# A change to a kernel

A Trainium2 kernel in raw Bass. Each change is traced through the code before it is run; then its result is given, and at the end why.

## The inputs

From the reference program:

~~~python
D_MODEL = 1024
BATCH = 1
SEQ = 1024
DEPTH = 1
CHUNK = 64
GDN_HEADS = 4
GDN_DK = 128
GDN_DV = 128
GDN_QK = GDN_HEADS * GDN_DK
GDN_VW = GDN_HEADS * GDN_DV
CONV_K = 4
FX_HEADS = 8
FX_DH = 64
FX_W = FX_HEADS * FX_DH
Q_BLOCK = 128
PEER_HEADS = 8
PEER_NKEYS = 128
PEER_DKEY = 256
PEER_TOPK = 16
PEER_NEXPERTS = PEER_NKEYS * PEER_NKEYS
PEER_TOKEN_BLOCK = 128
DEEPNORM_ALPHA = (2.0 * DEPTH) ** 0.25
DEEPNORM_BETA = (8.0 * DEPTH) ** -0.25
IN_SIZES = (GDN_QK, GDN_QK, GDN_VW, GDN_VW, GDN_HEADS, GDN_HEADS, FX_W, FX_W, FX_W, FX_HEADS, D_MODEL, D_MODEL)
IN_WIDTH = sum(IN_SIZES)
IN_VALUE_SEGMENTS = (2, 8)
kernel_name = 'hybrid_gdn_fox_peer_deepnorm'
_drawn_inputs = setup_inputs
def setup_inputs(seed: int = 0) -> dict:
    key = jax.random.key(seed)
    ks = jax.random.split(key, 20)
    f32 = jnp.float32
    L = DEPTH
    beta = DEEPNORM_BETA
    col_scale = np.ones((IN_WIDTH,), np.float32)
    off = np.cumsum((0,) + IN_SIZES)
    for seg in IN_VALUE_SEGMENTS:
        col_scale[off[seg]:off[seg + 1]] = beta
    nrm = jax.random.normal
    x = nrm(ks[0], (BATCH, SEQ, D_MODEL), f32)
    w_in = nrm(ks[1], (L, D_MODEL, IN_WIDTH), f32) * (D_MODEL ** -0.5) * jnp.asarray(col_scale)
    gdn_conv_w = nrm(ks[2], (L, CONV_K, 2 * GDN_QK + GDN_VW), f32) * (CONV_K ** -0.5)
    gdn_a_log = jnp.log(jax.random.uniform(ks[3], (L, GDN_HEADS), f32, 1.0, 16.0))
    dt = jnp.exp(jax.random.uniform(ks[4], (L, GDN_HEADS), f32, math.log(1e-3), math.log(1e-1)))
    gdn_dt_bias = dt + jnp.log(-jnp.expm1(-dt))
    gdn_norm_w = 1.0 + 0.02 * nrm(ks[5], (L, GDN_DV), f32)
    fox_f_bias = 2.0 + 0.1 * nrm(ks[6], (L, FX_HEADS), f32)
    w_out_gdn = nrm(ks[7], (L, GDN_VW, D_MODEL), f32) * (GDN_VW ** -0.5) * beta
    w_out_fox = nrm(ks[8], (L, FX_W, D_MODEL), f32) * (FX_W ** -0.5) * beta
    w_o = nrm(ks[9], (L, D_MODEL, D_MODEL), f32) * (D_MODEL ** -0.5) * beta
    ln1_g = 1.0 + 0.02 * nrm(ks[10], (L, D_MODEL), f32)
    ln1_b = 0.02 * nrm(ks[11], (L, D_MODEL), f32)
    peer_wq = nrm(ks[12], (L, D_MODEL, PEER_HEADS * PEER_DKEY), f32) * (D_MODEL ** -0.5)
    peer_keys = nrm(ks[13], (L, PEER_HEADS, 2, PEER_NKEYS, PEER_DKEY // 2), f32) * ((PEER_DKEY // 2) ** -0.5)
    peer_u = nrm(ks[14], (L, PEER_NEXPERTS, D_MODEL), f32) * (D_MODEL ** -0.5)
    peer_v = nrm(ks[15], (L, PEER_NEXPERTS, D_MODEL), f32) * beta
    ln2_g = 1.0 + 0.02 * nrm(ks[16], (L, D_MODEL), f32)
    ln2_b = 0.02 * nrm(ks[17], (L, D_MODEL), f32)
    return {'x': x, 'w_in': w_in, 'gdn_conv_w': gdn_conv_w, 'gdn_a_log': gdn_a_log, 'gdn_dt_bias': gdn_dt_bias, 'gdn_norm_w': gdn_norm_w, 'fox_f_bias': fox_f_bias, 'w_out_gdn': w_out_gdn, 'w_out_fox': w_out_fox, 'w_o': w_o, 'ln1_g': ln1_g, 'ln1_b': ln1_b, 'peer_wq': peer_wq, 'peer_keys': peer_keys, 'peer_u': peer_u, 'peer_v': peer_v, 'ln2_g': ln2_g, 'ln2_b': ln2_b}
def setup_inputs(seed=0):
    import zlib
    import numpy as np
    out = dict(_drawn_inputs(seed))
    spreads = {}
    factors = {'gdn_norm_w': 4.391, 'fox_f_bias': 35.928, 'ln2_g': 8.16, 'ln2_b': 8.214}
    for name, (base, spread) in spreads.items():
        noise = np.random.default_rng([zlib.crc32(name.encode()), seed]).standard_normal(out[name].shape)
        drawn = base * np.exp(spread * noise) if base else spread * noise
        out[name] = __import__('jax').numpy.asarray(drawn.astype(out[name].dtype))
    for name, factor in factors.items():
        out[name] = (out[name] * factor).astype(out[name].dtype)
    return out
~~~

## The kernel

This version passes the check below. Parts that the changes do not touch are left out, as marked.

~~~python
import concourse.bass as bass
from concourse import mybir
from contextlib import ExitStack
F32 = mybir.dt.float32
U32 = mybir.dt.uint32
ALU = mybir.AluOpType
ACT = mybir.ActivationFunctionType
AX = mybir.AxisListType
D = 1024
SEQ = 1024
P = 128
KB = D // P
T = 256
NB = SEQ // T
TT = T // P
NT = SEQ // P
GH = 4
FH = 8
# ... lines 19 to 24 left out
ROWS = 96
BETA0, FOX0 = 32, 64
LEVELS = 6
MA = (FH // 2) * 2 * TT
ARENA = 16070
NR = 15
LAG = 8
PROJECT = ([("sm", 0)] + [("conv", c) for c in range(13)] + [("z", 0), ("z", 1), ("rT", 0)]
           + [("fqk", c) for c in range(8)] + [("fv", 0), ("fv", 1)])
DELTA = [u for c in range(TT) for u in
         [("prod", c)] + [("lev", LEVELS * c + l) for l in range(LEVELS)] + [("wu", c), ("ws", c), ("o", c), ("og", c)]]
ATTEND = [("att", m) for m in range(MA + 1)] + [("ot", 0)]
MERGE = [("mix", i) for i in range(8)] + [("wo", i) for i in range(2 * TT)] + [("ln", tt) for tt in range(TT)]
CHOOSE = [u for i in range(PH) for u in (("top", 2 * i), ("top", 2 * i + 1), ("cand", i), ("sel", i))] + [("idx", 0)]
def order():
    early = [("sm", 0)] + [("conv", c) for c in range(13)] + [("rT", 0)]
    beside = [u for u in PROJECT if u not in early] + ATTEND[:-1]
    units = [(kind, 0, i) for kind, i in early]
    done = 0
    for n, (kind, i) in enumerate(DELTA):
        units.append((kind, 0, i))
# ... lines 46 to 51 stand in the diff
            units += [(kind, b, i) for kind, i in DELTA + ATTEND + MERGE]
        after = PROJECT if b + 1 < NB else []
        done = 0
        for n, (kind, i) in enumerate(CHOOSE):
            units.append((kind, b, i))
            upto = min(len(after), max(0, (n - 1) * len(after) // (len(CHOOSE) - 4)))
            units += [(k, b + 1, j) for k, j in after[done:upto]]
            done = max(done, upto)
        assert done == len(after)
    return units
UNITS = order()
SHARE = {"sm": 8.0, "conv": 3.5, "z": 5.0, "rT": 1.5, "fqk": 3.5, "fv": 5.0, "prod": 18.0, "lev": 5.0, "wu": 4.0,
         "ws": 3.0, "o": 4.0, "og": 8.0, "att": 4.0, "ot": 4.0, "mix": 9.0, "wo": 6.0, "ln": 9.0,
         "top": 3.5, "cand": 6.5, "sel": 6.5, "idx": 3.0}
def share(kind, b):
    return SHARE[kind] * (1.0 + 0.7 * b if kind == "att" else 1.0)
def pace():
    first = UNITS.index(("idx", 0, 0))
    last = UNITS.index(("idx", NB - 1, 0))
    total = sum(share(kind, b) for kind, b, i in UNITS[first + 1:last + 1])
    dots, toks = [0], [0]
    ready, run, lately = 0, 0.0, 0
    for n, (kind, b, i) in enumerate(UNITS):
        if kind == "sel":
# ... lines 76 to 80 left out
        else:
            run += share(kind, b)
# ... lines 83 to 97 left out
    fetch = []
    for n in range(NT):
        stored = UNITS.index(("sel", n // TT, 0)) + 1
        late = next(s for s in range(len(dots)) if dots[s] >= P * (n - 1) + 64) if n else 0
        fetch.append(max(stored, late))
    for n in range(NT):
        assert begun[n] > dotted[n] and (n == 0 or begun[n] > summed[n - 1])
        assert n < 3 or fetch[n] >= summed[n - 3] + 2
        assert fetch[n] <= next(s for s in range(len(dots)) if dots[s] > P * n)
# ... lines 107 to 117 left out
    return dots, toks, dotted, begun, summed, fetch, upos, vpos
DOTS, TOKS, DOTTED, BEGUN, SUMMED, FETCH, UPOS, VPOS = pace()
U_AT, V_AT = {p: k for k, p in enumerate(UPOS)}, {p: k for k, p in enumerate(VPOS)}
PITEMS = ([("sm", 0)] + [("qkv", c) for c in range(12)] + [("z", q) for q in range(4)]
          + [("fqk", c) for c in range(8)] + [("fv", q) for q in range(4)])
def home(name, n):
    if name == "pq":
# ... lines 125 to 135 stand in the diff
    return value
LOADS = item_loads()
def build(nc, x, xT, w_qkv, w_z, w_sm, w_fqk, w_fv, w_mix, w_out, w_pq, conv_w, bias96, alog96,
          norm_w, ln, eu, ev, out):
    ctx = ExitStack()
    with ctx:
# ... lines 142 to 147 left out
        def dram(name, *shape):
            return nc.dram_tensor(name, list(shape), F32, kind="Internal").ap()
        B = [ctx.enter_context(nc.psum_tensor(f"bank{i}", [P, 512], F32)) for i in range(8)]
        BY = B[6:8]
# ... lines 152 to 159 left out
        levmask = sb("levmask", [P, LEVELS + 1, P])
# ... lines 161 to 171 left out
        wslot = sb("wslot", [P, 2, 4096])
# ... lines 173 to 175 left out
        ring = sb("ring", [P, NR, D])
# ... lines 177 to 198 left out
        oTg = r.take(GH, T)
# ... lines 200 to 207 left out
        sm = [r.take(T, rows=ROWS) for _ in range(6)]
# ... lines 209 to 221 left out
        cand = Region(r.at).take(TT, 256)
# ... lines 223 to 236 left out
        kd, kbg, vb, vn, u, wT = kn, kbT, vt, qn, Tm, Pm
        o, og, osq = DTs, kbT, vt
# ... lines 239 to 253 left out
        xTs0, Osb0, oTf0 = (ring[:, 2 * k:2 * k + n, :] for k, n in ((0, 2), (1, 1), (2, 1)))
        xTs0 = xTs0.rearrange("p a (k t) -> p (a k) t", t=T)
        Osb0 = Osb0.rearrange("p a (k t) -> p (a k) t", t=512)
        oTf0 = oTf0.rearrange("p a (k t) -> p (a k) t", t=T)
        fkst0, kh0 = ring[:, 5, 0:512], ring[:, 5, 512:1024]
        fvs0_, cB0 = ring[:, 6, :], ring[:, 7, 0:512]
        vh0, sx0 = ring[:, 7, 512:1024], ring[:, 8, 0:512]
        pT0, cBd0 = ring[:, 8, 512:768], ring[:, 8, 768:1024]
# ... lines 262 to 267 stand in the diff
        Osb, kh, vh, cB = ([a] + [v] * (NB - 1) for a, v in ((Osb0, Osb_), (kh0, kh_), (vh0, vh_), (cB0, cB_)))
        sx, pT, cBd, oTf = ([a] + [v] * (NB - 1) for a, v in ((sx0, sx_), (pT0, pT_), (cBd0, cBd_), (oTf0, oTf_)))
        PN, PF = [BY] + [B[4:6]] * (NB - 1), [BY] + [B[2:4]] * (NB - 1)
        SB = [[BY[0:1], BY[0:1]]] + [[B[0:2], B[2:4]]] * (NB - 1)
        TB = [BY[1:2]] + [B[4:6]] * (NB - 1)
# ... lines 273 to 279 left out
        sg = r.take(2, 2, T)
        mt = r.take(2, T)
# ... lines 282 to 289 left out
        g = {k: sem("g_" + k) for k in (
            "sq", "ssum", "norm", "qk", "diff", "exps", "prod", "scaled", "kbg", "x0", "t0p",
            "t0", "ms", "lp", "lpe", "lt", "lx", "wu", "wte", "ws", "vn", "o", "S",
            "osq", "ss", "rt", "og", "ogt", "oT")}
# ... lines 294 to 296 left out
        s_T, s_Te, s_O, s_Oe = sem("s_T"), sem("s_Te"), sem("s_O"), sem("s_Oe")
        s_OT, s_OTe = sem("s_OT"), sem("s_OTe")
        s_ga, s_gb2, s_sga, s_sg, s_yb, s_mix = (sems(n) for n in ("s_ga", "s_gb2", "s_sga", "s_sg", "s_yb", "s_mix"))
# ... lines 300 to 303 left out
        s_row, s_dot, s_vq = sems("s_row", NR), sem("s_dot"), sem("s_vq")
        s_gel, s_wm, s_wT, s_w32, s_yev = (sem(n) for n in ("s_gel", "s_wm", "s_wT", "s_w32", "s_yev"))
        s_yv, s_ys, s_y, s_out, s_h = sem("s_yv"), sem("s_ys"), sem("s_y"), sems("s_out", 3), sems("s_hc", 3)
        block = ctx.enter_context(nc.Block())
        def flat(v):
# ... lines 309 to 315 stand in the diff
            return PB * b + MIXED[kind] + i
        @block.sync
        def _(sp):
            for dst, src in ((cw[:, :, :], conv_w), (bias_c[:, :], bias96), (alog_c[:, :], alog96),
                             (normB[:, :], norm_w.to_broadcast([P, P]))):
                sp.dma_start(dst, src).then_inc(s_cst, 16)
            for k in range(2):
                sp.dma_start(ln2B[:, k, :], ln[2 + k:3 + k, :].to_broadcast([P, D])).then_inc(s_cst, 16)
# ... lines 324 to 330 stand in the diff
                dst = weights(name, n) if name != "sm" else weights(name, n)[:, 0:KB * ROWS]
                sp.dma_start(dst.rearrange("p (k c) -> p k c", k=src.shape[1]), src).then_inc(s_w[half][q], 16)
            def fetch_xT(b):
                sp.dma_start(xTs[b], xT[:, b * T:(b + 1) * T].rearrange("(k p) t -> p k t", p=P)).then_inc(s_xT, 16)
            def next_items(b, first, n):
                for item in range(first + 4, first + 4 + n):
                    if item < len(PITEMS):
                        fetch(*PITEMS[item])
            def sm_(b, i):
                sp.wait_ge(s_proj, projected(b, "sm", 0))
                next_items(b, 0, 1)
            def conv(b, c):
# ... lines 343 to 348 stand in the diff
            def z(b, i):
                sp.wait_ge(s_proj, projected(b, "z", i))
                next_items(b, 13 + 2 * i, 2)
            def fqk(b, c):
                sp.wait_ge(s_proj, projected(b, "fqk", c))
                next_items(b, 17 + c, 1)
            def gates(tile):
                for dst, r0 in ((gB, 0), (bB, BETA0)):
                    for h in range(GH):
                        sp.dma_start(dst[:, h, :], d_rows[r0 + h:r0 + h + 1, tile * P:(tile + 1) * P]
                                     .to_broadcast([P, P])).then_inc(s_gb, 16)
            def rT(b, i):
                sp.wait_ge(s_rowst, 16 * (b + 1))
# ... lines 362 to 369 stand in the diff
                    sp.wait_ge(s_proj, PB * (b + 1))
                    fetch("mix", 1)
            def wu(b, c):
                if c + 1 < TT:
                    sp.wait_ge(g["wu"], TT * b + c + 1)
                    gates(TT * b + c + 1)
            def head(b, i):
                W, par = T * (b + 1), i % 2
                sp.dma_start(kh[b][:, par, 0:W], d_fk[i, :, 0:W]).then_inc(s_att[par], 16)
                sp.dma_start(vh[b][:, par, 0:W // P, :], d_fv[0:W, i * P:(i + 1) * P]
                             .rearrange("(k p) d -> p k d", p=P)).then_inc(s_att[par], 16)
            def forget(b, i, j):
                W, row = T * (b + 1), FOX0 + 2 * i + j
                sp.dma_start(cB[b][:, j, 0:W], d_rows[row:row + 1, 0:W].to_broadcast([P, W])).then_inc(s_cb[j], 16)
            def att(b, m):
                i, mm = m // 4, m % 4
                if m == 0:
                    if b:
                        sp.wait_ge(g["oT"], TT * (b + 1))
                    for j in range(2):
                        sp.wait_ge(s_fkst[j], 16 * 2 * (b + 1))
                    sp.wait_ge(s_fvst, 32 * (b + 1))
                    head(b, 0)
                    for j in range(2):
                        forget(b, 0, j)
                    if b:
                        sp.dma_start(xTm[b], xT[:, b * T:(b + 1) * T].rearrange("(k p) t -> p k t", p=P)
# ... lines 397 to 403 stand in the diff
                if mm % 2 and i + 1 < FH // 2:
                    sp.wait_ge(s_sc[1], (MA // 2) * b + m // 2 + 1)
                    forget(b, i + 1, mm // 2)
            def ot(b, i):
                sp.wait_ge(s_Oe, MA * (b + 1))
                sp.wait_ge(g["oT"], TT * (b + 1))
                sp.dma_start(h1, x[b * T:(b + 1) * T, :].rearrange("(t p) d -> p t d", p=P)).then_inc(s_xn, 16)
                for k in range(2):
                    sp.dma_start(ln1B[:, k, :], ln[k:k + 1, :].to_broadcast([P, D])).then_inc(s_xn, 16)
                if b + 1 < NB:
# ... lines 414 to 420 stand in the diff
            def wo(b, i):
                nh, tt = divmod(i, TT)
                if tt == TT - 1:
                    sp.wait_ge(s_nat, 2 * TT * b + i + 1)
                    if nh == 0:
                        for n in range(3):
                            fetch("pq", n)
                    elif b + 1 < NB:
                        for item in range(4):
                            fetch(*PITEMS[item])
            def ln_(b, tt):
                if tt == TT - 1:
                    sp.wait_ge(s_h1, TT * (b + 1))
                    sp.dma_start(d_h1[b * T:(b + 1) * T, :].rearrange("(t p) d -> p t d", p=P), h1).then_inc(s_h1st, 16)
            def scored(b, i):
                sp.wait_ge(s_scr, PH * b + i + 1)
                for n in (2 * i + 3, 2 * i + 4):
                    if n < 2 * PH:
                        fetch("pq", n)
            def top(b, n):
                if n == 0:
                    scored(b, 0)
            def sel(b, i):
                if i + 1 < PH:
                    scored(b, i + 1)
# ... lines 446 to 453 stand in the diff
            for n in range(3):
                sp.wait_ge(s_out[n], 16 * len(range(n, NT, 3)))
        @block.gpsimd
        def _(pool):
            pool.memset(ones[:, :], 1.0)
# ... lines 459 to 474 left out
            for l in range(LEVELS + 1):
# ... lines 476 to 489 left out
            def place_free(p):
                if p - NR in U_AT:
                    pool.wait_ge(s_dot, U_AT[p - NR] + 1)
                elif p - NR in V_AT:
                    pool.wait_ge(s_vq, V_AT[p - NR] // 4 + 1)
            def gather_u(k):
                n, c = divmod(k, SEL)
# ... lines 497 to 499 left out
                pool.indirect_dma_start(
                    out=ring[:, UPOS[k] % NR, :], out_offset=None, in_=eu,
# ... lines 502 to 504 left out
            def gather_v(k):
                n, i = divmod(k, P)
# ... lines 507 to 510 left out
                pool.indirect_dma_start(
                    out=ring[:, VPOS[k] % NR, :], out_offset=None, in_=ev,
# ... lines 513 to 522 left out
        def _(act):
            act.wait_ge(s_const, 1)
            act.wait_ge(s_cst, 16 * 6)
            act.activation(alog_c[:, :], alog_c[:, :], ACT.Exp).then_inc(s_cst2, 1)
            def experts(s):
                for n in range(NT):
# ... lines 529 to 536 left out
                    if s == BEGUN[n]:
                        act.wait_ge(s_wT, n + 1)
                        act.activation(wide32[:, :].rearrange("p (j r) -> p j r", j=4)[:, :, 0:1024:33],
                                       BY[0][:, 0:P].rearrange("p (j m) -> p j m", j=4), ACT.Copy).then_inc(s_w32, 1)
# ... lines 541 to 546 left out
            def sm_(b, i):
                act.wait_ge(s_smE, b + 1)
                act.activation(sm[2], sm[1], ACT.Exp, scale=-1.0)
                act.activation(sm[5], sm[0], ACT.Exp, scale=-1.0).then_inc(s_smX, 1)
                act.wait_ge(s_smU, b + 1)
                act.activation(sm[4], sm[3], ACT.Ln).then_inc(s_smL, 1)
            def conv(b, c):
# ... lines 554 to 558 left out
                if c < 12:
                    act.wait_ge(s_proj, projected(b, "conv", c))
# ... lines 561 to 565 left out
            def conv_on_pe(b, c):
                ci = 12 * (b - 1) + c
                if c < 12:
                    r = c % 2
                    act.wait_ge(s_proj, projected(b, "conv", c))
# ... lines 571 to 580 left out
                if c < 12:
                    act.wait_ge(s_cv, ci)
                    for k in range(4):
                        last = act.activation(diag[:, k, :], ident[:, :], ACT.Copy, scale=cw[:, c, k:k + 1])
# ... lines 585 to 590 left out
            def rT(b, i):
# ... lines 592 to 594 left out
            def fqk(b, c):
                i = c // 2
                act.wait_ge(s_proj, projected(b, "fqk", c))
                if c % 2 == 0:
                    act.activation(fqS[:, i, :], PF[b][0][:, 0:T], ACT.Copy, scale=FD ** -0.5).then_inc(s_fev[0], 1)
# ... lines 600 to 613 left out
            def prod(b, c):
# ... lines 615 to 619 left out
                act.activation(nr, nr, ACT.Exp, scale=-0.5).then_inc(g["norm"], 1)
                act.wait_ge(g["diff"], n + 1)
                act.activation(egB, gB, ACT.Exp)
                act.activation(DT, DT, ACT.Exp)
                act.activation(gd, gd, ACT.Exp)
                act.activation(egc, colS[:, 0:GH], ACT.Exp)
                act.activation(vt, qkvS[:, 8:12, c * P:(c + 1) * P], ACT.Copy).then_inc(g["exps"], 1)
            def lev(b, cl):
                c, l = divmod(cl, LEVELS)
                n = TT * b + c
                if l == 0:
                    act.wait_ge(g["prod"], n + 1)
                    for h in range(GH):
                        act.activation(kd[:, h, :], B[2][:, h * P:(h + 1) * P], ACT.Copy, scale=gd[:, h:h + 1])
                        last = act.activation(vb[:, h, :], B[3][:, h * P:(h + 1) * P], ACT.Copy,
                                              scale=colS[:, BETA0 + h:BETA0 + h + 1])
                    last.then_inc(g["scaled"], 1)
                    act.wait_ge(g["t0p"], n + 1)
                    act.activation(flat(Tm), B[1][:, :], ACT.Copy).then_inc(g["t0"], 1)
                act.wait_ge(g["lp"], n * LEVELS + l + 1)
                act.activation(flat(Pm), B[4][:, :], ACT.Copy).then_inc(g["lpe"], 1)
            def wu(b, c):
                act.wait_ge(g["wu"], TT * b + c + 1)
                act.activation(flat(wT), B[1][:, :], ACT.Copy).then_inc(g["wte"], 1)
            def o_(b, c):
# ... lines 645 to 648 left out
            def og_(b, c):
# ... lines 650 to 653 left out
                act.activation(oTg[:, :, c * P:(c + 1) * P],
                               B[0][:, :].rearrange("p (a b) -> p a b", a=GH), ACT.Copy).then_inc(g["oT"], 1)
            def att(b, m):
                if m < MA:
                    r, w = m % 2, (TT * b + m % TT + 1) * P
                    act.wait_ge(s_sc[r], (MA // 2) * b + m // 2 + 1)
                    act.activation(sx[b][:, r, 0:w], sx[b][:, r, 0:w], ACT.Exp, bias=nm[:, r:r + 1],
                                   accum_out=rsum[:, r:r + 1]).then_inc(s_ex[r], 1)
                if m:
                    nk = TT * b + (m - 1) % TT + 1
                    act.wait_ge(s_T, MA * b + m)
                    act.wait_ge(s_O, MA * b + m - 1)
                    for k0 in range(0, nk, 4):
                        k1 = min(nk, k0 + 4)
                        last = act.activation(flat(pT[b][:, k0:k1, :]), TB[b][k0 // 4][:, 0:(k1 - k0) * P], ACT.Copy)
                    last.then_inc(s_Te, 1)
            def ot(b, i):
                for tt in range(TT):
# ... lines 672 to 678 stand in the diff
                act.activation(sg[:, j, 0, :], B[3 * j][:, 0:T], ACT.Sigmoid).then_inc(s_sga[j], 1)
                act.wait_ge(s_gb2[j], done + 1)
                act.activation(sg[:, j, 1, :], B[3 * j + 2][:, 0:T], ACT.Sigmoid).then_inc(s_sg[j], 1)
            def ln_(b, tt):
                act.wait_ge(s_var, TT * b + tt + 1)
# ... lines 684 to 697 left out
            def top(b, n):
# ... lines 699 to 701 left out
            def cand_(b, i):
                if i + 1 < PH:
                    queries(PH * b + i + 1)
            def sel(b, i):
                it = PH * b + i
                act.wait_ge(s_gx, it + 1)
                act.activation(bv, bv, ACT.Exp).then_inc(s_gxe, 1)
                if i + 1 < PH:
                    scores(it + 1)
            def idx(b, i):
                act.wait_ge(s_iT, b + 1)
                if b >= 2:
                    act.wait_ge(s_vq, (P // 4) * TT * (b - 1))
# ... lines 715 to 721 stand in the diff
                    work[kind](b, i)
                experts(s + 1)
            for s in range(len(UNITS) + 1, len(DOTS)):
                experts(s)
        @block.vector
        def _(dve):
# ... lines 728 to 742 left out
            def moments(v, stats, mean_var):
# ... lines 744 to 748 left out
                return dve.tensor_scalar(mean_var[:, 1:2], mean_var[:, 1:2], 1e-5, None, ALU.add)
            def normed(v, gb, mean_var):
                dve.reciprocal(mean_var[:, 1:2], mean_var[:, 1:2])
# ... lines 752 to 756 left out
                return dve.tensor_tensor(v, v, gb[:, 1, :], ALU.add)
            def experts(s):
                for n in range(NT):
# ... lines 760 to 763 left out
                    if s == SUMMED[n] + 1:
                        dve.wait_ge(s_vq, (P // 4) * (n + 1))
                        for k in range(2):
                            last = dve.scalar_tensor_tensor(y[:, k * 512:(k + 1) * 512], y[:, k * 512:(k + 1) * 512],
                                                            ALPHA, BY[k][:, :], ALU.mult, ALU.add)
# ... lines 769 to 775 left out
                for k in range(DOTS[s - 1], DOTS[s]):
                    n, c = divmod(k, SEL)
# ... lines 778 to 782 left out
                    row = ring[:, p % NR, :]
                    dve.tensor_tensor_reduce(
                        out=row, in0=row, in1=h_cur[:, n % 3, :], scale=1.0, scalar=0.0,
                        op0=ALU.mult, op1=ALU.add, accum_out=dots[:, n % 2, c:c + 1]).then_inc(s_dot, 1)
            def sm_(b, i):
                dve.wait_ge(s_proj, projected(b, "sm", 0))
                dve.wait_ge(s_rowst, 16 * b)
                V, A, E, U, L, XS = sm
                dve.tensor_scalar(V, B[4][0:ROWS, 0:T], bias_c[:, :], None, ALU.add)
# ... lines 792 to 795 left out
                dve.tensor_scalar(U, E, 1.0, None, ALU.add).then_inc(s_smU, 1)
                dve.drain()
                dve.tensor_scalar(A, U, -1.0, None, ALU.add)
# ... lines 799 to 804 left out
                dve.reciprocal(A, A)
# ... lines 806 to 825 left out
                dve.tensor_tensor_scan(rows[FOX0:FOX0 + FH, :], onesr[FOX0:FOX0 + FH, :], U[FOX0:FOX0 + FH, :],
                                       fcarry[FOX0:FOX0 + FH, :], ALU.mult, ALU.add).then_inc(s_rows, 1)
                dve.drain()
                dve.tensor_copy(fcarry[FOX0:FOX0 + FH, :], rows[FOX0:FOX0 + FH, T - 1:T])
            def conv(b, c):
# ... lines 831 to 845 left out
            def prod(b, c):
# ... lines 847 to 878 left out
            def lev(b, cl):
                c, l = divmod(cl, LEVELS)
                n = TT * b + c
                dve.drain()
                if l == 0:
                    dve.wait_ge(g["prod"], n + 1)
# ... lines 885 to 893 left out
                    dve.wait_ge(g["scaled"], n + 1)
                    for h in range(GH):
                        last = dve.tensor_scalar(kbg[:, h, :], B[2][:, h * P:(h + 1) * P], be[:, h:h + 1], None, ALU.mult)
                    last.then_inc(g["kbg"], 1)
                    dve.drain()
                    dve.wait_ge(g["t0"], n + 1)
                dve.wait_ge(g["lt"], n * LEVELS + l + 1)
                if l < LEVELS - 1:
                    dve.tensor_tensor(flat(Tm), flat(Tm), B[1][:, :], ALU.subtract)
                dve.tensor_tensor(flat(X), flat(X), B[0][:, :], ALU.subtract).then_inc(g["lx"], 1)
                if l + 2 < LEVELS:
                    dve.tensor_tensor(MS[:, l % 2, :, :], MT, levmask[:, l + 3:l + 4, :].to_broadcast([P, GH, P]),
                                      ALU.mult).then_inc(g["ms"], 1)
            def wu(b, c):
                dve.drain()
                dve.wait_ge(g["wu"], TT * b + c + 1)
                dve.tensor_copy(flat(u), B[2][:, :])
            def ws(b, c):
                dve.drain()
                dve.wait_ge(g["ws"], TT * b + c + 1)
                dve.tensor_tensor(flat(vn), flat(u), B[3][:, :], ALU.subtract).then_inc(g["vn"], 1)
            def o_(b, c):
                dve.wait_ge(g["o"], TT * b + c + 1)
                for h in range(GH):
                    last = dve.scalar_tensor_tensor(state[:, h, :], state[:, h, :], egB[:, h, P - 1:P],
                                                    B[5][:, h * P:(h + 1) * P], ALU.mult, ALU.add)
                last.then_inc(g["S"], 1)
            def og_(b, c):
                n = TT * b + c
                dve.wait_ge(g["osq"], n + 1)
                dve.tensor_reduce(ss, osq, AX.X, ALU.add)
                dve.drain()
                dve.tensor_scalar(ss, ss, 1.0 / P, 1e-6, ALU.mult, ALU.add).then_inc(g["ss"], 1)
                dve.wait_ge(g["rt"], n + 1)
                dve.reciprocal(rs4, rs4)
                dve.drain()
                for h in range(GH):
                    dve.scalar_tensor_tensor(og[:, h, :], o[:, h, :], rs4[:, h:h + 1], normB[:, :], ALU.mult, ALU.mult)
                dve.drain()
                dve.wait_ge(s_natev[c], 4 * b + 1)
                dve.tensor_tensor(flat(og), flat(og), zs[:, c, :], ALU.mult).then_inc(g["og"], 1)
            def att(b, m):
                if m == 0 and b:
                    dve.wait_ge(g["oT"], TT * (b + 1))
                if m < MA:
                    i, mm, r = m // 4, m % 4, m % 2
                    j, qt = divmod(mm, TT)
                    nk = TT * b + qt + 1
                    if qt == 0:
                        dve.wait_ge(s_cb[j], 16 * (4 * b + i + 1))
                        dve.tensor_tensor(cBd[b], cB[b][:, j, b * T:(b + 1) * T].rearrange("p (a b) -> p a b", a=TT),
                                          negup[:, None, :].to_broadcast([P, TT, P]), ALU.add)
                        dve.drain()
                    dve.wait_ge(s_S[r], (MA // 2) * b + m // 2 + 1)
                    dve.wait_ge(s_T, max(0, MA * b + m - 1))
                    n_full = (nk - 1) * P
                    for k0 in range(0, n_full, 512):
                        k1 = min(n_full, k0 + 512)
                        dve.tensor_tensor(sx[b][:, r, k0:k1], SB[b][r][k0 // 512][:, 0:k1 - k0], cB[b][:, j, k0:k1],
# ... lines 953 to 957 left out
                    dve.tensor_reduce(nm[:, r:r + 1], sx[b][:, r, 0:nk * P], AX.X, ALU.max, negate=True).then_inc(s_sc[r], 1)
                if m:
                    i, mm, r = (m - 1) // 4, (m - 1) % 4, (m - 1) % 2
                    j, qt = divmod(mm, TT)
                    dve.wait_ge(s_O, MA * b + m)
                    dve.reciprocal(rinv[:, r:r + 1], rsum[:, r:r + 1])
# ... lines 964 to 976 stand in the diff
                nh, tt = divmod(i, TT)
                if i == 0:
                    dve.wait_ge(s_xn, 48 * (b + 1))
                part = h1[:, tt, nh * 512:(nh + 1) * 512]
                dve.wait_ge(s_nat, 2 * TT * b + i + 1)
                dve.scalar_tensor_tensor(part, part, ALPHA, B[4 + tt][:, :], ALU.mult, ALU.add).then_inc(s_natev[tt], 1)
            def ln_(b, tt):
# ... lines 984 to 987 left out
            def top(b, n):
                i, j = divmod(n, 2)
# ... lines 990 to 998 left out
            def cand_(b, i):
                dve.drain()
                for tt in range(TT):
                    dve.tensor_tensor(cand[:, tt, :].rearrange("p (a b) -> p a b", a=TOPK),
                                      tv[:, 0, tt, :, None].to_broadcast([P, TOPK, TOPK]),
                                      tv[:, 1, tt, None, :].to_broadcast([P, TOPK, TOPK]), ALU.add)
                dve.drain()
                for tt in range(TT):
                    top16(cand[:, tt, :], bv[:, tt, :], bi[:, tt, :])
# ... lines 1008 to 1016 left out
            def sel(b, i):
                it, e0 = PH * b + i, TT * b % (2 * TT)
                for src, f, k in ((ba, fa, 0), (bb, fb, 1)):
# ... lines 1020 to 1028 left out
                    dve.tensor_reduce(flat(f), eq, AX.X, ALU.add)
                    dve.drain()
                dve.scalar_tensor_tensor(eidx[:, e0:e0 + TT, i, :], fa, float(P), fb, ALU.mult, ALU.add)
                dve.scalar_tensor_tensor(eidf[:, :, i * TOPK:(i + 1) * TOPK], fa, float(P), fb, ALU.mult, ALU.add)
                dve.wait_ge(s_gxe, it + 1)
                dve.tensor_reduce(gsum, bv, AX.X, ALU.add)
                dve.drain()
                dve.reciprocal(gsum, gsum)
                dve.drain()
# ... lines 1038 to 1044 stand in the diff
                experts(s + 1)
            for s in range(len(UNITS) + 1, len(DOTS)):
                experts(s)
        @block.tensor
        def _(pe):
            pe.wait_ge(s_const, 1)
            def experts(s):
                for n in range(NT):
                    if s == BEGUN[n]:
                        pe.wait_ge(s_wm, n + 1)
                        pe.wait_ge(s_yev, n)
                        pe.transpose(BY[0][:, 0:P], wgt[:, :], ident[:, :]).then_inc(s_wT, 1)
                        pe.wait_ge(s_w32, n + 1)
                for q in range(TOKS[s - 1] // 4, TOKS[s] // 4):
# ... lines 1059 to 1062 left out
                    for k in range(2):
                        for j in range(4):
                            at = (32 * j + m) * 32
                            last = pe.matmul(BY[k][32 * j:32 * j + 32, :], wide32[:, at:at + 32],
                                             ring[:, VPOS[4 * q + j] % NR, k * 512:(k + 1) * 512],
                                             start=(m == 0), stop=(m == 31))
                    last.then_inc(s_vq, 1)
            def arrived(b, name, n):
                half, q, size = home(name, n)
                pe.wait_ge(s_w[half][q], 16 * LOADS[b, name, n])
            def block_mm(bank, w, rhs, nk=KB, k0=0):
                for k in range(nk):
                    last = pe.matmul(bank, w[:, k0 + k, :], rhs[:, k, :], start=(k == 0), stop=(k == nk - 1))
                return last
# ... lines 1077 to 1084 left out
            def item(name, n, k):
                return weights(name, n).rearrange("p (k c) -> p k c", k=k)
            def sm_(b, i):
                pe.wait_ge(s_xT, 16 * (b + 1))
                arrived(b, "sm", 0)
                for k in range(2):
                    pe.wait_ge(s_natev[k], 4 * b)
                w = weights("sm", 0)[:, 0:KB * ROWS].rearrange("p (k c) -> p k c", k=KB)
                block_mm(B[4][0:ROWS, 0:T], w, xTs[b]).then_inc(s_proj, 1)
            def conv(b, c):
                if c < 12:
                    arrived(b, "qkv", c)
# ... lines 1097 to 1099 left out
                    block_mm(B[2 + c % 2][:, 0:T], item("qkv", c, KB), xTs[b]).then_inc(s_proj, 1)
# ... lines 1101 to 1110 left out
            def by_token(b, name, i):
                for q in (2 * i, 2 * i + 1):
                    arrived(b, name, q)
                    w = item(name, q, 2)
                    for kk in range(2):
                        k = 2 * q + kk
                        for tt in range(TT):
                            last = pe.matmul(PN[b][tt][:, :], xTs[b][:, k, tt * P:(tt + 1) * P], w[:, kk, :],
# ... lines 1119 to 1126 left out
            def rT(b, i):
# ... lines 1128 to 1134 left out
            def fqk(b, c):
                arrived(b, "fqk", c)
# ... lines 1137 to 1140 left out
                block_mm(PF[b][c % 2][:, 0:T], item("fqk", c, KB), xTs[b]).then_inc(s_proj, 1)
# ... lines 1142 to 1148 left out
            def prod(b, c):
# ... lines 1150 to 1169 left out
                heads(B[5], kn, qn).then_inc(g["prod"], 1)
            def lev(b, cl):
                c, l = divmod(cl, LEVELS)
# ... lines 1173 to 1177 left out
                now = n * LEVELS + l
# ... lines 1179 to 1183 left out
                if l < LEVELS - 1:
                    heads(B[1], X, Pm)
                heads(B[0], Pm, X).then_inc(g["lt"], 1)
            def wu(b, c):
                n = TT * b + c
                pe.wait_ge(g["lx"], n * LEVELS + LEVELS)
                pe.wait_ge(g["kbg"], n + 1)
                heads(B[1], kbg, X)
                heads(B[2], X, vb).then_inc(g["wu"], 1)
            def ws(b, c):
# ... lines 1194 to 1202 stand in the diff
                    pe.matmul(B[4][:, s], QK[:, h, :], vn[:, h, :], start=False, stop=True)
                heads(B[5], kd, vn).then_inc(g["o"], 1)
            def og_(b, c):
                n = TT * b + c
                pe.wait_ge(g["og"], n + 1)
                transpose4(B[0], og).then_inc(g["ogt"], 1)
            def att(b, m):
# ... lines 1210 to 1212 left out
                elif m == 0:
                    for k in range(2):
                        pe.wait_ge(s_natev[k], 2)
                if m < MA:
                    i, mm, r = m // 4, m % 4, m % 2
                    j, qt = divmod(mm, TT)
# ... lines 1219 to 1221 left out
                    pe.wait_ge(s_sc[r], (MA // 2) * b + m // 2)
# ... lines 1223 to 1225 left out
                    for k0 in range(0, w, 512):
                        k1 = min(w, k0 + 512)
                        last = pe.matmul(SB[b][r][k0 // 512][:, 0:k1 - k0], fqS[rows_, i, qt * P:(qt + 1) * P],
                                         kh[b][rows_, i % 2, k0:k1], start=True, stop=True)
                    last.then_inc(s_S[r], 1)
                if m:
                    i, mm, r = (m - 1) // 4, (m - 1) % 4, (m - 1) % 2
                    j, qt = divmod(mm, TT)
                    nk = TT * b + qt + 1
                    pe.wait_ge(s_ex[r], (MA // 2) * b + (m - 1) // 2 + 1)
                    pe.wait_ge(s_Oe, MA * b + m - 1)
                    for k in range(nk):
                        last = pe.transpose(TB[b][k // 4][:, (k % 4) * P:(k % 4 + 1) * P],
                                            sx[b][:, r, k * P:(k + 1) * P], ident[:, :])
                    last.then_inc(s_T, 1)
                    pe.wait_ge(s_Te, MA * b + m)
                    for k in range(nk):
# ... lines 1243 to 1248 stand in the diff
                pe.wait_ge(g["S"], TT * (b + 1))
                for tt in range(TT):
                    transpose4(B[4 + tt % 2], Osb[b][:, tt, :].rearrange("p (a b) -> p a b", a=4)).then_inc(s_OT, 1)
            def mix(b, i):
                j, done = i % 2, 4 * b + i // 2
# ... lines 1254 to 1261 stand in the diff
                block_mm(bo_, w, oTg, nk=4, k0=16)
                block_mm(bb_, w, xTm[b], k0=8).then_inc(s_gb2[j], 1)
                pe.wait_ge(s_sga[j], done + 1)
                block_mm(ba_, w, oTf[b], nk=4, k0=20).then_inc(s_yb[j], 1)
            def wo(b, i):
                nh, tt = divmod(i, TT)
                if i == 0:
                    for j in range(2):
                        pe.wait_ge(s_mix[j], 4 * (b + 1))
                arrived(b, "wo", nh)
                pe.wait_ge(s_natev[tt], 4 * b + 2 + nh)
                w = item("wo", nh, KB)
# ... lines 1274 to 1277 left out
            def ln_(b, tt):
# ... lines 1279 to 1283 left out
            def queries(b, i):
                pe.wait_ge(s_pqe, PH * b + i)
                for j in range(2):
                    arrived(b, "pq", 2 * i + j)
                    last = block_mm(B[0][:, j * T:(j + 1) * T], item("pq", 2 * i + j, 9), h1T)
                last.then_inc(s_pq, 1)
            def scores(b, i):
                pe.wait_ge(s_pqe, PH * b + i + 1)
                pe.wait_ge(s_sce, PH * b + i)
                for j in range(2):
                    w = item("pq", 2 * i + j, 9)
# ... lines 1295 to 1299 left out
            def top(b, n):
# ... lines 1301 to 1304 left out
            def cand_(b, i):
                if i + 1 < PH:
                    queries(b, i + 1)
            def sel(b, i):
                if i + 1 < PH:
                    scores(b, i + 1)
            def idx(b, i):
                pe.wait_ge(s_sel, PH * (b + 1))
                for tt in range(TT):
# ... lines 1314 to 1320 stand in the diff
                    work[kind](b, i)
                experts(s + 1)
            for s in range(len(UNITS) + 1, len(DOTS)):
                experts(s)
def kernel(x, w_in, gdn_conv_w, gdn_a_log, gdn_dt_bias, gdn_norm_w, fox_f_bias, w_out_gdn, w_out_fox,
# ... lines 1326 to 1343 left out
    arrays = {
# ... lines 1345 to 1351 left out
        "w_mix": np.ascontiguousarray(np.concatenate(
# ... lines 1353 to 1355 left out
        "w_pq": np.ascontiguousarray(np.concatenate([blocks(np.asarray(peer_wq)[0], 128), keys], 2)),
# ... lines 1357 to 1360 left out
        "ln": np.ascontiguousarray(np.concatenate([ln1_g, ln1_b, ln2_g, ln2_b], 0)),
# ... lines 1362 to 1365 left out
    aps = {k: nc.dram_tensor("in_" + k, v.shape, mybir.dt.from_np(v.dtype), kind="ExternalInput").ap()
           for k, v in arrays.items()}
    out = nc.dram_tensor("out", (SEQ, D), F32, kind="ExternalOutput").ap()
# ... lines 1369 to 1371 left out
~~~

## The check

Each version is built for the chip and then run in the instruction-level simulator with its race detector on. The run must end, and the outputs must be finite and agree with the reference within bounds. A version can fail by a data race, a semaphore race, a deadlock, NaN or inf, wrong values, a read of memory that it has not written, or a refusal by the build. The simulator fills memory that was never written with NaN and refuses most reads of bytes that still belong to an earlier tile.

## Change 1, to the kernel above

~~~diff
--- before.py
+++ after.py
@@ -46,6 +46,9 @@
         upto = (n + 1) * len(beside) // len(DELTA)
         units += [(k, 0, j) for k, j in beside[done:upto]]
         done = upto
+        if kind == "lev" and i % LEVELS:
+            c, l = divmod(i, LEVELS)
+            units += [("gt", 0, 8 * c + m) for m in range((l - 1) * 8 // 5, l * 8 // 5)]
     units += [(kind, 0, i) for kind, i in ATTEND[-1:] + MERGE]
     for b in range(NB):
         if b:
@@ -125,11 +128,16 @@
         return 0, n % 3, 9 * P
     if name in ("mix", "wo"):
         return n % 2, 0, 24 * P if name == "mix" else 32 * P
+    if name == "gt":
+        return 0, n % 2, 16 * P
+    if name == "mo":
+        return 1, n % 4, 8 * P
     return 1, PITEMS.index((name, n)) % 4, 8 * P
 def item_loads():
     count, value = {}, {}
     for b in range(NB):
-        for name, n in PITEMS + [("mix", i) for i in range(8)] + [("wo", 0), ("wo", 1)] + [("pq", n) for n in range(16)]:
+        merge = [("mix", i) for i in range(8)] if b else [("gt", i) for i in range(8)] + [("mo", i) for i in range(8)]
+        for name, n in PITEMS + merge + [("wo", 0), ("wo", 1)] + [("pq", n) for n in range(16)]:
             half, q, _ = home(name, n)
             count[half, q] = count.get((half, q), 0) + 1
             value[b, name, n] = count[half, q]
@@ -262,6 +270,7 @@
         fkst0, kh0, cB0, sx0 = (v.rearrange("p (a b) -> p a b", a=2) for v in (fkst0, kh0, cB0, sx0))
         pT0, cBd0 = (v.rearrange("p (a b) -> p a b", a=2) for v in (pT0, cBd0))
         vh0 = vh0.rearrange("p (a b c) -> p a b c", a=2, b=TT)
+        sg0 = ring[:, 9:13, :].rearrange("p a (i k t) -> p (a i) k t", i=2, k=2)
         xTs, xTm = [xTs0] + [xTs_] * (NB - 1), [xTs0] + [xTm_] * (NB - 1)
         fkst = [fkst0] + [fkst_] * (NB - 1)
         fvs = [[fvs0_[:, 0:512], fvs0_[:, 512:1024]]] + [fvs_] * (NB - 1)
@@ -309,7 +318,7 @@
             return v.rearrange("p a b -> p (a b)")
         def weights(name, n):
             half, q, size = home(name, n)
-            return wslot[:, half, q * (9 if half == 0 else 8) * P:q * (9 if half == 0 else 8) * P + size]
+            return wslot[:, half, q * size:(q + 1) * size]
         PB = 25
         MIXED = {"sm": 1, "conv": 2, "z": 14, "fqk": 16, "fv": 24}
         def projected(b, kind, i):
@@ -324,7 +333,8 @@
             def source(name, n):
                 return {"sm": lambda: w_sm, "z": lambda: w_z[:, 2 * n:2 * n + 2, :], "fv": lambda: w_fv[:, 2 * n:2 * n + 2, :],
                         "wo": lambda: w_out[n], "qkv": lambda: w_qkv[n], "fqk": lambda: w_fqk[n],
-                        "mix": lambda: w_mix[n], "pq": lambda: w_pq[n]}[name]()
+                        "mix": lambda: w_mix[n], "gt": lambda: w_mix[n][:, 0:16, :], "mo": lambda: w_mix[n][:, 16:24, :],
+                        "pq": lambda: w_pq[n]}[name]()
             def fetch(name, n):
                 half, q, size = home(name, n)
                 src = source(name, n)
@@ -343,6 +353,8 @@
                 if c < 12:
                     sp.wait_ge(s_proj, projected(b, "conv", c))
                     next_items(b, 1 + c, 1)
+                if b == 0 and c in (6, 8):
+                    fetch("gt", (c - 6) // 2)
                 if c == 3:
                     sp.wait_ge(s_rows, b + 1)
                     sp.dma_start(d_rows[:, b * T:(b + 1) * T], rows).then_inc(s_rowst, 16)
@@ -362,8 +374,17 @@
                 for j in range(2):
                     sp.wait_ge(s_mix[j], 4 * b)
                 gates(TT * b)
+            def gt(b, m):
+                i, k = divmod(m, 2)
+                if k == 0:
+                    return
+                sp.wait_ge(s_gb2[i % 2], i // 2 + 1)
+                if i + 2 < 8:
+                    fetch("gt", i + 2)
+                elif i == 7:
+                    fetch("wo", 0)
             def prod(b, c):
-                if c == 0:
+                if c == 0 and b:
                     sp.wait_ge(s_scr, PH * b)
                     fetch("mix", 0)
                 if c == 0 and b:
@@ -397,7 +418,8 @@
                                      ).then_inc(s_xTm, 16)
                     else:
                         sp.wait_ge(s_proj, PB)
-                        fetch("mix", 1)
+                        for n in range(4):
+                            fetch("mo", n)
                 if mm == 0 and i + 1 < FH // 2:
                     sp.wait_ge(s_O, MA * b + m)
                     head(b, i + 1)
@@ -414,7 +436,12 @@
                     fetch_xT(b + 1)
             def mix(b, i):
                 sp.wait_ge(s_yb[i % 2], 4 * b + i // 2 + 1)
-                if i < 6:
+                if b == 0:
+                    if i < 4:
+                        fetch("mo", i + 4)
+                    elif i == 7:
+                        fetch("wo", 1)
+                elif i < 6:
                     fetch("mix", i + 2)
                 else:
                     fetch("wo", i - 6)
@@ -446,8 +473,8 @@
             fetch_xT(0)
             for item in range(4):
                 fetch(*PITEMS[item])
-            work = {"sm": sm_, "conv": conv, "z": z, "fqk": fqk, "rT": rT, "prod": prod, "wu": wu, "att": att, "ot": ot,
-                    "mix": mix, "wo": wo, "ln": ln_, "top": top, "sel": sel}
+            work = {"sm": sm_, "conv": conv, "z": z, "fqk": fqk, "rT": rT, "prod": prod, "wu": wu, "att": att, "gt": gt,
+                    "ot": ot, "mix": mix, "wo": wo, "ln": ln_, "top": top, "sel": sel}
             for kind, b, i in UNITS:
                 if kind in work:
                     work[kind](b, i)
@@ -672,7 +699,18 @@
                     act.wait_ge(s_OT, TT * b + tt + 1)
                     act.activation(oTf[b][:, :, tt * P:(tt + 1) * P],
                                    B[4 + tt % 2][:, :].rearrange("p (a b) -> p a b", a=4), ACT.Copy).then_inc(s_OTe, 1)
+            def gt(b, m):
+                i, k = divmod(m, 2)
+                j, done = i % 2, i // 2
+                if k == 0:
+                    act.wait_ge(s_ga[j], done + 1)
+                    act.activation(sg0[:, i, 0, :], B[3][:, 0:T], ACT.Exp, scale=-1.0).then_inc(s_sga[j], 1)
+                else:
+                    act.wait_ge(s_gb2[j], done + 1)
+                    act.activation(sg0[:, i, 1, :], B[5][:, 0:T], ACT.Exp, scale=-1.0).then_inc(s_sg[j], 1)
             def mix(b, i):
+                if b == 0:
+                    return
                 j, done = i % 2, 4 * b + i // 2
                 act.wait_ge(s_ga[j], done + 1)
                 act.wait_ge(s_mix[j], done)
@@ -715,7 +753,7 @@
                 act.activation(idxT[:, TT * b % (2 * TT):TT * b % (2 * TT) + TT, :],
                                B[0][:, 0:TT * P].rearrange("p (a b) -> p a b", a=TT), ACT.Copy).then_inc(s_ixT, 1)
             work = {"sm": sm_, "conv": conv, "z": z, "rT": rT, "fqk": fqk, "fv": fv, "prod": prod, "lev": lev, "wu": wu,
-                    "o": o_, "og": og_, "att": att, "ot": ot, "mix": mix, "ln": ln_, "top": top, "cand": cand_,
+                    "o": o_, "og": og_, "att": att, "ot": ot, "gt": gt, "mix": mix, "ln": ln_, "top": top, "cand": cand_,
                     "sel": sel, "idx": idx}
             for s, (kind, b, i) in enumerate(UNITS):
                 if kind in work:
@@ -964,13 +1002,23 @@
                     dve.drain()
                     dve.tensor_scalar(Osb[b][:, qt, i * P + FD * j:i * P + FD * (j + 1)], TB[b][0][:, 0:FD],
                                       rinv[:, r:r + 1], None, ALU.mult).then_inc(s_Oe, 1)
+            def gt(b, m):
+                i, k = divmod(m, 2)
+                if k == 0:
+                    return
+                dve.wait_ge(s_sga[i % 2], i // 2 + 1)
+                dve.wait_ge(s_sg[i % 2], i // 2 + 1)
+                dve.tensor_scalar(sg0[:, i, :, :], sg0[:, i, :, :], 1.0, None, ALU.add)
+                dve.drain()
+                dve.reciprocal(sg0[:, i, :, :], sg0[:, i, :, :])
             def mix(b, i):
                 j, done = i % 2, 4 * b + i // 2
+                gates = sg[:, j, :, :] if b else sg0[:, i, :, :]
                 dve.drain()
                 dve.wait_ge(s_sg[j], done + 1)
                 dve.wait_ge(s_yb[j], done + 1)
                 for k in range(2):
-                    dve.tensor_tensor(mt[:, k, :], sg[:, j, k, :], B[3 * j + 1 - k][:, 0:T], ALU.mult)
+                    dve.tensor_tensor(mt[:, k, :], gates[:, k, :], B[3 * j + 1 - k][:, 0:T], ALU.mult)
                 dve.drain()
                 dve.tensor_tensor(mixT[:, i, :], mt[:, 0, :], mt[:, 1, :], ALU.add).then_inc(s_mix[j], 1)
             def wo(b, i):
@@ -1038,7 +1086,7 @@
                 dve.tensor_tensor(gate[:, e0:e0 + TT, i, :], bv,
                                   gsum[:, :, None].to_broadcast([P, TT, TOPK]), ALU.mult).then_inc(s_sel, 1)
             work = {"sm": sm_, "conv": conv, "prod": prod, "lev": lev, "wu": wu, "ws": ws, "o": o_, "og": og_, "att": att,
-                    "mix": mix, "wo": wo, "ln": ln_, "top": top, "cand": cand_, "sel": sel}
+                    "gt": gt, "mix": mix, "wo": wo, "ln": ln_, "top": top, "cand": cand_, "sel": sel}
             for s, (kind, b, i) in enumerate(UNITS):
                 if kind in work:
                     work[kind](b, i)
@@ -1194,9 +1242,13 @@
                 n = TT * b + c
                 pe.wait_ge(g["wte"], n + 1)
                 pe.wait_ge(g["S"], n)
+                if b == 0:
+                    pe.wait_ge(s_sga[1], 2 * (c + 1))
                 heads(B[3], wT, state).then_inc(g["ws"], 1)
             def o_(b, c):
                 pe.wait_ge(g["vn"], TT * b + c + 1)
+                if b == 0:
+                    pe.wait_ge(s_sg[1], 2 * (c + 1))
                 for h in range(GH):
                     s = slice(h * P, (h + 1) * P)
                     pe.matmul(B[4][:, s], qg[:, h, :], state[:, h, :], start=True, stop=False)
@@ -1243,6 +1295,20 @@
                         last = pe.matmul(TB[b][0][:, 0:FD], pT[b][:, k, :], vh[b][:, i % 2, k, FD * j:FD * (j + 1)],
                                          start=(k == 0), stop=(k == nk - 1))
                     last.then_inc(s_O, 1)
+            def gt(b, m):
+                i, k = divmod(m, 2)
+                j, done = i % 2, i // 2
+                arrived(b, "gt", i)
+                if m % 8 == 0:
+                    pe.wait_ge(g["scaled"], m // 8 + 1)
+                    pe.wait_ge(g["kbg"], m // 8 + 1)
+                w = item("gt", i, 16)
+                if i:
+                    pe.wait_ge((s_sga, s_sg)[k][1 - j], (i - 1) // 2 + 1)
+                if k == 0:
+                    block_mm(B[3][:, 0:T], w, xTs[b]).then_inc(s_ga[j], 1)
+                else:
+                    block_mm(B[5][:, 0:T], w, xTs[b], k0=8).then_inc(s_gb2[j], 1)
             def ot(b, i):
                 pe.wait_ge(s_Oe, MA * (b + 1))
                 pe.wait_ge(g["oT"], TT * (b + 1))
@@ -1254,8 +1320,14 @@
                 if i == 0:
                     pe.wait_ge(s_OTe, TT * (b + 1))
                     pe.wait_ge(s_xTm, 16 * b)
+                pe.wait_ge(s_mix[j], done)
+                if b == 0:
+                    arrived(b, "mo", i)
+                    w = item("mo", i, 8)
+                    block_mm(B[3 * j + 1][:, 0:T], w, oTg, nk=4)
+                    block_mm(B[3 * j][:, 0:T], w, oTf[b], nk=4, k0=4).then_inc(s_yb[j], 1)
+                    return
                 arrived(b, "mix", i)
-                pe.wait_ge(s_mix[j], done)
                 w = item("mix", i, 24)
                 ba_, bo_, bb_ = (B[3 * j + k][:, 0:T] for k in range(3))
                 block_mm(ba_, w, xTm[b]).then_inc(s_ga[j], 1)
@@ -1314,7 +1386,7 @@
                     last = pe.transpose(B[0][:, tt * P:(tt + 1) * P], eidf[:, tt, :], ident[:, :])
                 last.then_inc(s_iT, 1)
             work = {"sm": sm_, "conv": conv, "z": z, "rT": rT, "fqk": fqk, "fv": fv, "prod": prod, "lev": lev, "wu": wu,
-                    "ws": ws, "o": o_, "og": og_, "att": att, "ot": ot, "mix": mix, "wo": wo, "ln": ln_, "top": top,
+                    "ws": ws, "o": o_, "og": og_, "att": att, "ot": ot, "gt": gt, "mix": mix, "wo": wo, "ln": ln_, "top": top,
                     "cand": cand_, "sel": sel, "idx": idx}
             for s, (kind, b, i) in enumerate(UNITS):
                 if kind in work:
~~~

### Trace

1. Hunks in order.
 - `order()` adds sixteen `("gt", 0, m)` units after levels 1 to 5.
 - `home` and `item_loads` add `gt` (half 0, two slots of 16P) and `mo` (half 1, four slots of 8P) for block 0.
 - `sg0` is a view of ring rows 9 to 12.
 - `weights` now uses `q * size`.
 - `source` slices `w_mix`. SP fetches `gt` at conv 6 and 8, in `gt`, `mo` at att 0 and in `mix`, and moves `wo`.
 - ACT, DVE and PE gain `gt`. ACT skips block 0 in `mix`. DVE picks `gates`.
 - PE adds waits in `ws` and `o_`, and `mix` for block 0 has only the two output products.
 - The work tables gain `gt`.

2. Unit list. `range((l - 1) * 8 // 5, l * 8 // 5)` gives l=1: 0; l=2: 1,2; l=3: 3; l=4: 4,5; l=5: 6,7. With `8 * c`, m covers 0 to 15 once. All precede `wu` of their chunk. `SHARE` has no `gt`. The printed `total` starts after `idx` of block 0, so it never meets one. Whether the `else: run += share(kind, b)` branch can see an earlier unit depends on left-out lines 76 to 80. That `run` is spread against `total` suggests it counts the same units.

3. Weight slots. pq: q*9P, as before. The four-slot items: q*8P, as before. `mix` and `wo` have q=0. `gt` takes columns 0:2048 and 2048:4096, which exactly fill 4096. `mo` 3 ends at 4096. Each `src.shape[1]` (16, 8) times 128 equals its slot.

4. Load counts, half 0, block 0. q0 receives gt 0,2,4,6, then wo 0, then pq 0: values 1 to 6. q1 receives gt 1,3,5,7, then pq 1. `item_loads` lists the same sequence. Can two loads be in flight on one semaphore? `fetch("gt", i + 2)` follows `sp.wait_ge(s_gb2[i % 2], i // 2 + 1)`, signalled by the last matmul reading gt i, which itself waited for arrival. wo 0 spans both slots and is fetched at i=7, after waits for gt 6 (unit 13) and gt 7. The Trainium skill's DMA page warns that only the full count per in-flight transfer proves landing, and here each transfer is consumed before the next one on its semaphore.

5. Half 1. att 0 waits `s_proj` for PB=25 = 1+12+2+8+2, so all 29 items have been consumed. mo 0..3 go to q0..3. In mix i<4, `s_yb` shows mo i read, then mo i+4 reuses slot i. wo 1 at i=7 follows waits for yb of 6 and 7. Next come the items of block 1 at `wo` i=3, after `s_nat`. Order on q0 is items, mo 0, mo 4, wo 1, which matches. SP `prod` drops the old `mix 0` load only when b is 0. For b≥1 it still follows `s_scr`.

6. Banks 3 and 5 at entry. Bank 3 is read by ACT as `vb`, which increments `scaled`. gt m=0 waits `scaled` 1, and m=8 waits 2. Bank 5 is written by `heads(B[5], kn, qn)`. Is its reader finished? Its reading lines are left out (885 to 893 lie in the span). Any DVE read there precedes `kbg` on the strictly FIFO Vector queue, and any ACT read there precedes `scaled`. Both are awaited. The levels themselves use banks 0, 1 and 4 only. Side work in block 0 uses banks 6 and 7.

7. Reuse inside `gt`. i=1,k=0 waits `s_sga[0]`≥1, the reader of i=0's bank 3. i=4,k=1 waits `s_sg[1]`≥(3//2)+1=2, the reader of i=3's bank 5. i=7 waits index 0 for 4. Each matches the previous reader.

8. Exit. `ws` for chunk 0 waits `s_sga[1]`≥2, reached by i=3; chunk 1 waits 4, reached by i=7. `o_` waits the same values of `s_sg[1]` before writing bank 5. Bank 4's `o` product is unrelated to gates. These close the return of banks 3 and 5 to the delta rule.

9. Accumulation groups. `block_mm` into bank 3 starts and stops within one unit, so no other matmul with `start=True` lands in an open group. The PSUM page's rule about clearing a bank's bits is respected.

10. Counters. `gt` increments `s_ga`, `s_gb2`, `s_sga` and `s_sg` four times per j, so block 1 with `done = 4 * b + i // 2` finds 4 and waits 5. Block-0 `mix` still increments `s_yb` and `s_mix` four times. No total is off.

11. `sg0` storage. Rows 9:13 give 4096 floats; (a i) is 8, k 2, t 256. Strides 1024 and 512 merge. Printed block-0 views end at row 8; left-out lines 239 to 253 cannot be checked. Writer: ACT Exp with both halves before the DVE read, by `s_sga` and `s_sg` ≥ i//2+1. The add and reciprocal have a `drain` between them, and `mix` drains first. Could an expert gather overwrite rows 9 to 12 early? Gathers need expert indices from DVE `sel` of block 0, after every `mix` on the same queue; the exact Pool wait is in left-out lines.

12. Values. 1/(1+exp(-x)) is the sigmoid, and x of unit scale cannot overflow. Gate 0 comes from weight rows 0:8 and multiplies bank 3j+1 (`oTg`, rows 16:20, now 0:4). Gate 1 from rows 8:16 multiplies bank 3j (`oTf`, rows 20:24, now 4:8). The pairing is the old one. `xTs[0]` and `xTm[0]` are the same `xTs0`, loaded before `sm`, and `fetch_xT(1)` writes `xTs_`, another buffer.

13. Block-0 `mix` banks: 0, 1 for j=0 and 3, 4 for j=1. i=0 waits `s_OTe`, so ACT's reads of banks 4 and 5 are finished. Banks 0 and 1 were read for `oT` and `wT`, and `ot` waits `g["oT"]` 2. Bank 3 was read by DVE for `vn`, before `S`, which `ot` awaits. Later trips wait `s_mix[j]` ≥ i//2, issued after DVE read both banks.

14. Deadlock. PE gt 0 needs the load issued at conv 6 and `kbg` from level 0. gt 2 needs SP's load from unit gt 1, which waits only on PE's gt 1. ACT waits only on PE, and DVE only on ACT. Every wait points at the same or an earlier unit, so all five orders agree. SP's waits in `gt` of chunk 0 do not delay `gates` for chunk 1, which wait for `g["wu"]`, signalled by PE after those `gt` units.

15. Early use of half 0 from conv 6: the printed users (`mix`, `wo`, `pq`) do not touch it before then in block 0.

16. Weighing. No printed line leaves an access open. The riskiest new access is the gate matmul into bank 5 during the levels. It is closed by `pe.wait_ge(g["kbg"], m // 8 + 1)` at entry and `pe.wait_ge(s_sg[1], 2 * (c + 1))` at exit. Residual risk lies in left-out lines, the pacing lines among them. The forecast is a pass.

Verdict before the run: it passes the check (chance of passing: 85 in 100).

### Result

The version passed the check. It also gave the right result on a Trainium2 chip.

## Why change 1 passed

A near version failed with a data race:

~~~text
PsumBankConflict: PSUM bank conflict (core 0): DVE READ(bank7) and the earlier PE WRITE(bank7) both use PSUM bank 7, partitions 0-31, and nothing orders them: the earlier instruction is PE instruction #318 and engine DVE is only synchronized with PE instructions through #308.
Prior Instruction I-19055 :  PE Matmult out=[dt.float32@bank7_set+256:[[512, 128], [1, 256]]] in=[dt.float32@ring_set+256:[[15360, 128], [1, 256]], dt.float32@wslot_set+1152:[[8192, 128], [1, 128]]] start_tensor_calc=False stop_tensor_calc=False tile_size=(128, 128) tile_position=(0, 0) 
[cut]
~~~

From that version to this one (the hunks that bear on the fault; 3 others are left out):

~~~diff
--- before.py
+++ after.py
@@ -39,7 +39,5 @@
 def order():
     early = [("sm", 0)] + [("conv", c) for c in range(13)] + [("rT", 0)]
-    beside = [u for u in PROJECT if u not in early]
-    for m in range(MA + 1):
-        beside += [("att", m)] + ([("gt", m // 2)] if m % 2 else [])
+    beside = [u for u in PROJECT if u not in early] + ATTEND[:-1]
     units = [(kind, 0, i) for kind, i in early]
     done = 0
@@ -49,4 +47,7 @@
         units += [(k, 0, j) for k, j in beside[done:upto]]
         done = upto
+        if kind == "lev" and i % LEVELS:
+            c, l = divmod(i, LEVELS)
+            units += [("gt", 0, 8 * c + m) for m in range((l - 1) * 8 // 5, l * 8 // 5)]
     units += [(kind, 0, i) for kind, i in ATTEND[-1:] + MERGE]
     for b in range(NB):
@@ -697,10 +700,13 @@
                     act.activation(oTf[b][:, :, tt * P:(tt + 1) * P],
                                    B[4 + tt % 2][:, :].rearrange("p (a b) -> p a b", a=4), ACT.Copy).then_inc(s_OTe, 1)
-            def gt(b, i):
+            def gt(b, m):
+                i, k = divmod(m, 2)
                 j, done = i % 2, i // 2
-                act.wait_ge(s_ga[j], done + 1)
-                act.activation(sg0[:, i, 0, :], BY[0][:, T:2 * T], ACT.Exp, scale=-1.0).then_inc(s_sga[j], 1)
-                act.wait_ge(s_gb2[j], done + 1)
-                act.activation(sg0[:, i, 1, :], BY[1][:, T:2 * T], ACT.Exp, scale=-1.0).then_inc(s_sg[j], 1)
+                if k == 0:
+                    act.wait_ge(s_ga[j], done + 1)
+                    act.activation(sg0[:, i, 0, :], B[3][:, 0:T], ACT.Exp, scale=-1.0).then_inc(s_sga[j], 1)
+                else:
+                    act.wait_ge(s_gb2[j], done + 1)
+                    act.activation(sg0[:, i, 1, :], B[5][:, 0:T], ACT.Exp, scale=-1.0).then_inc(s_sg[j], 1)
             def mix(b, i):
                 if b == 0:
@@ -1234,7 +1243,11 @@
                 pe.wait_ge(g["wte"], n + 1)
                 pe.wait_ge(g["S"], n)
+                if b == 0:
+                    pe.wait_ge(s_sga[1], 2 * (c + 1))
                 heads(B[3], wT, state).then_inc(g["ws"], 1)
             def o_(b, c):
                 pe.wait_ge(g["vn"], TT * b + c + 1)
+                if b == 0:
+                    pe.wait_ge(s_sg[1], 2 * (c + 1))
                 for h in range(GH):
                     s = slice(h * P, (h + 1) * P)
@@ -1283,13 +1296,18 @@
                                          start=(k == 0), stop=(k == nk - 1))
                     last.then_inc(s_O, 1)
-            def gt(b, i):
+            def gt(b, m):
+                i, k = divmod(m, 2)
                 j, done = i % 2, i // 2
                 arrived(b, "gt", i)
+                if m % 8 == 0:
+                    pe.wait_ge(g["scaled"], m // 8 + 1)
+                    pe.wait_ge(g["kbg"], m // 8 + 1)
+                w = item("gt", i, 16)
                 if i:
-                    pe.wait_ge(s_sga[1 - j], (i - 1) // 2 + 1)
-                    pe.wait_ge(s_sg[1 - j], (i - 1) // 2 + 1)
-                w = item("gt", i, 16)
-                block_mm(BY[0][:, T:2 * T], w, xTs[b]).then_inc(s_ga[j], 1)
-                block_mm(BY[1][:, T:2 * T], w, xTs[b], k0=8).then_inc(s_gb2[j], 1)
+                    pe.wait_ge((s_sga, s_sg)[k][1 - j], (i - 1) // 2 + 1)
+                if k == 0:
+                    block_mm(B[3][:, 0:T], w, xTs[b]).then_inc(s_ga[j], 1)
+                else:
+                    block_mm(B[5][:, 0:T], w, xTs[b], k0=8).then_inc(s_gb2[j], 1)
             def ot(b, i):
                 pe.wait_ge(s_Oe, MA * (b + 1))
~~~

The easiest place to break was the bank that the moved gate products share with an engine still reading it. They now go to `B[3]` and `B[5]` during levels 1 to 5. On entry, `pe.wait_ge(g["scaled"], m // 8 + 1)` and the `kbg` wait follow the printed `B[3]` read by ACT. The readers of what `prod` wrote to `B[5]` stand in left-out lines. Between products, `(s_sga, s_sg)[k][1 - j]` waits for ACT's previous read. On exit, `s_sga[1]` guards `heads(B[3], wT, state)` and `s_sg[1]` guards `heads(B[5], kd, vn)`.

The near version wrote `BY[1][:, T:2 * T]`, which is bank 7. The message's PE write at bank7+256, with wslot+1152 (block 9) as weights, fits the `k0=8` product at k=1. Block-0 attention also uses `BY[1]` through `TB`. The DVE read is likely the `Osb` scaling of `TB[b][0]`. DVE waits on `s_O`, but nothing in the near `gt` made PE wait for `s_Oe`. Separate columns do not help: the message and the Trainium skill's PSUM page both make bank and partition quadrant the unit of conflict. The new banks, placement and guards remove that sharing. The passing version gave the right result in the simulator and on the chip.

The trace in hindsight. The forecast was right. Steps 6 to 8 decided it, with the closing waits for banks 3 and 5. Step 6 is false where it says "The levels themselves use banks 0, 1 and 4 only": level 0 also reads `B[2]` and `B[3]` on ACT and `B[2]` on DVE. Levels 1 to 5, after which `gt` units stand, print only 0, 1 and 4, so the conclusion holds. Step 6 noted that side work uses banks 6 and 7, the banks where the near version put its gate products; the message names bank 7. Steps 2, 6 and 11 rested partly on left-out lines: `pace()`, the readers of bank 5, and the gather waits. The pass settles those doubts for this version.

To carry over. When a matmul is moved beside other work, list every engine that reads its PSUM bank there, whatever the columns, and find the wait that orders each reader with the write, both on entry and when the bank is handed back.
